# A change to a kernel

A Trainium2 kernel in raw Bass for eight cores. Each change is traced through the code before it is run; then its result is given, and at the end why.

## The inputs

From the reference program:

~~~python
D_MODEL = 2048
BATCH = 1
SEQ = 8192
DEPTH = 1
DEC_BATCH = 4
DEC_SEQ = 2048
HEAD_DIM = 128
N_HEADS_A = 8
N_KV_A = 2
N_HEADS_B = 8
D_A = N_HEADS_A * HEAD_DIM
D_KV_A = N_KV_A * HEAD_DIM
D_B = N_HEADS_B * HEAD_DIM
D_MIX = D_A + D_B
D_IN = D_A + 2 * D_KV_A + D_A + 4 * D_B
N_META = 16
GRID_W = 64
WIN_R_MAX = 8
WIN_C = 16
Q_BLOCK = 128
ROPE_THETA = 10000.0
EPS = 1e-6
def setup_inputs(seed: int = 0) -> dict:
    key = jax.random.key(seed)
    ks = jax.random.split(key, 12)
    f32 = jnp.float32
    return {
        "x_prompt": jax.random.normal(ks[0], (BATCH, SEQ, D_MODEL), f32),
        "x_sample": jax.random.normal(ks[1], (DEC_BATCH, DEC_SEQ, D_MODEL), f32),
        "meta_tokens": jax.random.normal(ks[2], (N_META, D_MODEL), f32),
        "norm_w": 1.0 + 0.02 * jax.random.normal(ks[3], (DEPTH, D_MODEL), f32),
        "w_in": jax.random.normal(ks[4], (DEPTH, D_MODEL, D_IN), f32) * D_MODEL ** -0.5,
        "q_norm_a": 1.0 + 0.02 * jax.random.normal(ks[5], (DEPTH, HEAD_DIM), f32),
        "k_norm_a": 1.0 + 0.02 * jax.random.normal(ks[6], (DEPTH, HEAD_DIM), f32),
        "q_norm_b": 1.0 + 0.02 * jax.random.normal(ks[7], (DEPTH, HEAD_DIM), f32),
        "k_norm_b": 1.0 + 0.02 * jax.random.normal(ks[8], (DEPTH, HEAD_DIM), f32),
        "rpb": 0.1 * jax.random.normal(ks[9], (DEPTH, N_HEADS_B, 2 * WIN_R_MAX - 1, 2 * WIN_C - 1), f32),
        "w_out": jax.random.normal(ks[10], (DEPTH, D_MIX, D_MODEL), f32) * D_MIX ** -0.5,
    }
~~~

## The kernel

This version passes the check below. Parts that the changes do not touch are left out, as marked.

~~~python
import contextlib
import numpy as np
import concourse.bass as bass
import concourse.mybir as mybir
from concourse.bass_utils import run_bass_kernel_spmd
F32 = mybir.dt.float32
BF16 = mybir.dt.bfloat16
ACT = mybir.ActivationFunctionType
ALU = mybir.AluOpType
AX = mybir.AxisListType
D = 2048
HD = 128
NEG = -30000.0
EPS = 1e-6
NCORES = 8
META = 12
G_QA, G_ZA, G_QB, G_KB, G_VB, G_ZB, G_OUT = 0, 6, 10, 14, 18, 22, 26
C_KV = 1024
SEQS = (
    {"tag": "p", "slots": 12, "own": 2, "nk": 64, "cls": (0, 1, 2, 2, 2, 2, 3, 4), "ncls": 5,
     "kts": [list(range(b, b + 5)) for b in range(8)]},
    {"tag": "s", "slots": 10, "own": 0, "nk": 16, "cls": (0, 1, 2, 2, 2, 2, 2, 2), "ncls": 3,
# ... lines 23 to 25 left out
    def __init__(self):
        self.steps, self.cnt, self.n = [], {}, {}
    def num(self, name):
        self.n[name] = self.n.get(name, 0) + 1
        return self.n[name] - 1
    def get(self, name):
        return self.cnt.get(name, 0)
    def add(self, kind, it, **incs):
        s = dict(it)
        s["kind"], s["at"] = kind, dict(self.cnt)
        for name, by in incs.items():
            self.cnt[name] = self.cnt.get(name, 0) + by
        self.steps.append(s)
def pipe(items, stages):
    n = len(items)
    for t in range(n + max(d for d, _ in stages)):
        for d, fn in stages:
            if 0 <= t - d < n:
                fn(items[t - d])
        yield
def vpos(seq, c):
    return (c + 51) % 64 if c < seq["nk"] else 64
def make_plan():
    P = Plan()
    groups = []
    for _ in SEQS:
        for hp in range(4):
# ... lines 53 to 56 left out
    def cast(g):
        P.add("cast", {"g": g}, dcast=16)
        cast_at[g] = P.get("dcast")
    hold = [True]
    def issue():
        if len(loaded) < len(groups):
            i = len(loaded) % (4 if len(loaded) < 4 else 2)
            g = groups[len(loaded)]
            P.add("wl", {"g": g, "slot": i, "cast": cast_at.get(g)}, **{f"dw{i}": 16})
            loaded.append((i, P.get(f"dw{i}")))
    used = [0]
    def next_w(g):
        while not hold[0] and len(loaded) < used[0] + 2 and len(loaded) < len(groups):
            issue()
        assert groups[used[0]] == g
        used[0] += 1
        return loaded[used[0] - 1]
# ... lines 74 to 76 left out
    def load(it):
        if it.get("src"):
            it["x"] = P.num("x")
            P.add("load", {**it, "bias_free": free["pr"][0]}, **{f"dxf{it['x'] % 2}": 16})
    def sq(it):
        if it.get("src"):
            P.add("sq", {**it, "pv_free": r_free[0]["pv"] if "vt" in it else P.get("pv")}, xst=3)
    def sc(it):
        if it.get("src"):
            P.add("sc", it, xb=1)
    def tr(it):
        if it.get("src"):
            it["pair"] = P.num("pair") % 2
            P.add("tr", it, xtr=1)
            it["xtr"] = P.get("xtr")
    def trev_a(it):
        if it.get("src"):
            P.add("trev", {**it, "chunks": (0, 8)})
            it["chunks"] = (8, 16)
    def trev(it):
        if it.get("src"):
            P.add("trev", {**it, "pfree": it.get("pfree", P.get("proj"))}, **{f"pr{it['pair']}": 1})
            xT[it["slot"]] = (f"pr{it['pair']}", P.get(f"pr{it['pair']}"))
    def pj(it):
        if it.get("first"):
            it["grp"]["w"] = next_w(it["grp"]["g"])
        it["pu"] = P.num("u") % 2
        P.add("pj", {**it, "w": it["grp"]["w"], "xT": xT.get(it.get("slot"))}, proj=1)
        it["proj"] = P.get("proj")
    def ev(it):
        pu = it["pu"]
        if it["what"] == "qk":
            it["k"] = P.num("k")
        if it["what"] == "z":
            P.add("zev", it, **{f"ev{pu}": 1})
        else:
            P.add("ev", it, **{f"ev{pu}": 1})
        it["ev"] = (f"ev{pu}", P.get(f"ev{pu}"))
    def rope(it):
        if it.get("rope"):
            it["r"] = P.num("rope") % 4
            it["bex_free"] = r_free[0]["bex"]
            P.add("rope", it, **{f"drope{it['r']}": 16})
            it["rope_at"] = P.get(f"drope{it['r']}")
    def kst(it):
        if it["what"] == "qk":
            P.add("kst", it, qst=4, qp={0: 1, 1: 4}.get(it["g"], 0))
            it["qst"], it["qp"] = P.get("qst"), P.get("qp")
    def qtok(it):
        if it["what"] == "qk":
            P.add("qtok", it, qr=1 if it["g"] == 0 else 0, qt=1)
    def qtr(it):
        if it["what"] == "qk":
            P.add("qtr", it, ttr=1)
            it["ttr"] = P.get("ttr")
    def qcp(it):
        if it["what"] == "qk":
            P.add("qcp", it, tcp=1)
    def kv(it):
        it["pu"] = P.num("u") % 2
        it["k"] = P.num("k")
        it["r_free"] = dict(r_free[0] if it["t"] < 13 else P.cnt)
        for name in ("sc", "pv", "xtr", "asc"):
            it["r_free"][name] = it["r_free"].get(name, 0)
        P.add("kv", {**it, "xT": xT[it["slot"]]}, proj=1)
        it["proj"] = P.get("proj")
    def vev(it):
        P.add("vev", it, vev=1)
        it["vev"] = P.get("vev")
    def kev(it):
        P.add("kev", it, **{f"ev{it['pu']}": 1})
        it["ev"] = (f"ev{it['pu']}", P.get(f"ev{it['pu']}"))
    marks = {"out": 0, "aproj": 0}
    r_free = [{}]
    free = {"sc": [0, 0], "pv": [0, 0], "xtr": [0, 0], "pr": [(0, 0), (0, 0)]}
    def bproj(seq, hp, by_tile=False):
        P.add("ones_b", {"hp": hp, "pv_at": P.get("pv")})
        own, n = seq["own"], seq["slots"]
        items = []
        for name, g, slots in (("KBT", G_KB, list(range(n)) + [META]), ("VBE", G_VB, list(range(n)) + [META]),
                               ("QTB", G_QB, range(own, own + 8)), ("ZGB", G_ZB, range(own, own + 8))):
            grp = {"g": g + hp}
            for i, slot in enumerate(slots):
                items.append({"dst": name, "slot": slot, "grp": grp, "first": i == 0, "hp": hp, "j": i if name[0] in "QZ" else slot,
                              "what": {"K": "qk", "Q": "qk", "V": "v", "Z": "z"}[name[0]], "g": {"K": 3, "Q": 2}.get(name[0], 0) if name[0] in "KQ" else None,
                              "sc_free": free["sc"][hp % 2], "pv_free": free["pv"][hp % 2], "xtr_free": free["xtr"][hp % 2]})
        if by_tile:
            n = seq["slots"] + 1
            items = [it for pair in zip(items[:n], items[n:2 * n]) for it in pair] + items[2 * n:]
            yield from pipe(items, [(6, qtr), (0, pj), (4, qtok), (1, ev), (1, kst), (6, qcp)])
            return
        yield from pipe(items, [(3, qtr), (0, pj), (1, ev), (1, kst), (2, qtok), (3, qcp)])
    def bias(seq, hp):
        P.add("bias", {"hp": hp, "tag": seq["tag"], "ncls": seq["ncls"], "pr": free["pr"][hp % 2], "out": marks["out"]}, **{f"dbias{hp % 2}": 16})
    def battn(seq, hp, gen, inside, after):
        items = [{"b": b, "hl": hl, "hp": hp, "cls": seq["cls"][b], "kts": [META] + seq["kts"][b], "q": b} for b in range(8) for hl in range(2)]
        ready = {"dbias": P.get(f"dbias{hp % 2}"), "tcp": P.get("tcp"), "z": (P.get("ev0"), P.get("ev1"))}
        pv0 = P.get("pv")
        for n, it in enumerate(items):
            it.update(ready)
            it["pv_free"] = pv0 + max(0, n - 2)
        def bs(it):
            it["pair"] = P.num("pair") % 2
            it["i"] = P.num("b")
            P.add("bs", it, sc=1)
            it["sc"] = P.get("sc")
        def badd(it):
            P.add("badd", it, **{f"pr{it['pair']}": 1})
            it["add"] = (f"pr{it['pair']}", P.get(f"pr{it['pair']}"))
        def bexp(it):
            P.add("bexp", it, bex=1)
            it["bex"] = P.get("bex")
        def bpv(it):
            P.add("bpv", it, pv=1)
            it["pv"] = P.get("pv")
        def bfin(it):
            P.add("bfin", it, rl=1, og=1)
        done = 0
        for n, _ in enumerate(pipe(items, [(0, bs), (0, badd), (0, bexp), (1, bpv), (1, bfin)])):
            want = min(inside, (n + 1) * inside // 16)
            for _ in range(want - done):
                next(gen, None)
            done = want
        for _ in range(after):
            next(gen, None)
        free["sc"][hp % 2], free["pv"][hp % 2] = P.get("sc"), P.get("pv")
        free["pr"][hp % 2] = (P.get("pr0"), P.get("pr1"))
        o = {"src": "ZGB", "hp": hp, "pair": P.num("pair") % 2, "pfree": marks["out"]}
        P.add("tr", {**o, "og": P.get("og")}, xtr=1)
        o["xtr"] = P.get("xtr")
        P.add("trev", o, **{f"pr{o['pair']}": 1})
        free["xtr"][hp % 2] = P.get("xtr")
    def kvphase(seq):
        nk = seq["nk"]
        items = []
        for t in range(nk + 1):
            it = {"t": t, "np": 128 if t < nk else 16, "what": "qk", "g": 1, "dst": "KAT", "tag": seq["tag"], "rope": (seq["tag"], t), "vt": vpos(seq, t)}
            if t == nk and seq["tag"] == "p":
                it.update(src=("p", META), slot=10 + t % 2, plain=True)
            elif t == nk:
                it["slot"] = META
            elif seq["tag"] == "p":
                it.update(src=("xall", t), slot=10 + t % 2, plain=True)
            elif t < 10:
                it["slot"] = t
            else:
                it.update(src=("rest", t - 10), slot=8 + t % 2)
            items.append(it)
        yield from pipe(items, [(0, load), (3, tr), (5, vev), (3, trev), (5, kev), (2, rope), (5, kst), (2, sc), (1, sq), (6, qtok),
                                (7, qtr), (7, qcp), (4, kv)])
    def aproj(seq):
        P.add("qrope", {"tag": seq["tag"]}, gq=1)
        items = []
        for what, g in (("qk", G_QA), ("z", G_ZA)):
            for hp in range(4):
                grp = {"g": g + hp}
                for j in range(8):
                    items.append({"dst": "QTA" if what == "qk" else "ZGA", "slot": seq["own"] + j, "j": j, "grp": grp, "first": j == 0, "hp": hp,
                                  "what": what, "g": 0, "tag": seq["tag"], "rope": False})
        yield from pipe(items, [(4, qtr), (0, pj), (1, ev), (3, qtok), (1, kst), (4, qcp)])
    def aattn(seq):
        nk = seq["nk"]
        begin = {"begin": {name: P.get(name) for name in ("tcp", "og", "ev0", "pr0", "pr1")}}
        units = []
        for h in range(8):
            for qc in range(2):
                for u in range(nk // 3 + 1):
                    units.append({"h": h, "qc": qc, "u": u, "cs": list(range(3 * u, min(3 * u + 3, nk + 1))), "nk": nk, "end": u == nk // 3, **begin})
        def score(it):
            it["i"] = P.num("a")
            it["tri"] = P.num("tri") % 2
            P.add("as", it, asc=1)
            it["asc"] = P.get("asc")
            P.add("aexp", it, **{f"tx{it['tri']}": 1})
            it["exp"] = (f"tx{it['tri']}", P.get(f"tx{it['tri']}"))
        def apv(it):
            P.add("apv", it, pv=1)
            if it["end"]:
                P.add("aoev", {**it, "pv": P.get("pv"), "e": P.num("oe") % 2}, oev=1, rl=1, og=1)
        todo = [g for g in groups[26:34] + groups[34:50] + groups[50:58] if g not in cast_at] if seq["tag"] == "p" else []
        for n, _ in enumerate(pipe(units, [(0, score), (2, apv)])):
            if todo and n % 11 == 1:
                cast(todo.pop(0))
        for h2 in range(4):
            o = {"src": "OGA", "h2": h2, "pair": P.num("pair") % 2}
            P.add("tr", {**o, "og": P.get("og")}, xtr=1)
            o["xtr"] = P.get("xtr")
            P.add("trev", {**o, "pv_at": P.get("pv")}, **{f"pr{o['pair']}": 1})
    def outproj(seq):
        ot = (P.get("pr0"), P.get("pr1"))
        items = []
        for n in range(8):
            grp = {"g": G_OUT + n}
            for j in range(8):
                items.append({"what": "out", "grp": grp, "first": j == 0, "j": j, "n": n, "tag": seq["tag"], "own": seq["own"], "ot": ot})
        def xres(it):
            it["y"] = P.num("y") % 4
            P.add("xres", it, **{f"dxr{it['y']}": 16})
            it["xres"] = P.get(f"dxr{it['y']}")
        def yst(it):
            P.add("yst", it, **{f"dout{it['y']}": 16})
        yield from pipe(items, [(4, ev), (4, yst), (0, xres), (3, pj)])
    def norms(seq, ticks=1):
        slots = list(range(seq["slots"])) + ([META] if seq["tag"] == "p" else [])
        items = [{"src": (seq["tag"], s), "slot": s, "pfree": marks["aproj"]} for s in slots]
        if ticks == 1:
            yield from pipe(items, [(0, load), (3, tr), (3, trev), (2, sc), (1, sq)])
        else:
            spread = [it if n == 0 else {} for it in items for n in range(ticks)]
            yield from pipe(spread, [(8, tr), (8, trev_a), (9, trev), (6, sc), (4, sq), (0, load)])
    for seq in SEQS:
        p = seq["tag"] == "p"
        gen = bproj(seq, 0, p)
        if p:
            for i, _ in enumerate(norms(seq)):
                if i == 6:
                    P.add("rpb", {}, dcr=16)
                if i == 8:
                    issue()
                    issue()
                    hold[0] = False
                if i >= 4:
                    next(gen)
                    next(gen)
        bias(seq, 0)
        for _ in gen:
            pass
        if p:
            P.add("wkv", {}, dwk=16)
            P.add("shift", {}, sh=4)
        n = seq["slots"] + 1
        for hp in range(3):
            bias(seq, hp + 1)
            gen = bproj(seq, hp + 1)
            battn(seq, hp, gen, 2 * n + 8, 2)
            for _ in gen:
                pass
            if p and hp == 1:
                P.add("wsc", {}, wsc=1)
        P.add("qrld", {"tag": seq["tag"], "row_free": P.get("proj")}, dqr=16)
        r_free[0] = dict(P.cnt)
        gen = kvphase(seq)
        battn(seq, 3, gen, 17, 0)
        for _ in gen:
            pass
        for _ in aproj(seq):
            pass
        marks["aproj"] = P.get("proj")
        aattn(seq)
        if seq["tag"] == "p":
            P.add("wkv", {}, dwk=16)
            gen = norms(SEQS[1], 4)
        else:
            gen = iter(())
        for _ in outproj(seq):
            next(gen, None)
        for _ in gen:
            pass
        marks["out"] = P.get("proj")
    return P
def build_program():
    P = make_plan()
    nc = bass.Bass("TRN2", target_bir_lowering=False)
    es = contextlib.ExitStack()
    def dram(name, shape, kind="ExternalInput", dt=F32):
        return nc.dram_tensor(name, list(shape), dt, kind=kind).ap()
# ... lines 343 to 350 left out
    wbf = nc.dram_tensor("wbf", [G_OUT + 8, 128, 16 * 256], BF16).ap()
# ... lines 352 to 356 left out
    with es:
        base = (nc.sbuf_base + 63) // 64 * 64
        cursor = [base]
        def place(name, shape, dt, offset=None):
            size = int(np.prod(shape[1:])) * (4 if dt == F32 else 2)
            if offset is None:
                offset = cursor[0]
                cursor[0] += (size + 31) // 32 * 32
            return nc.alloc_sbuf_tensor_at(name, list(shape), dt, offset=offset)
        def area(size):
            cursor[0] += (size + 31) // 32 * 32
            return cursor[0] - (size + 31) // 32 * 32
        identb = place("identb", [128, 128], BF16)
# ... lines 370 to 378 left out
        qt = [place(f"qt{i}", [128, 256], BF16) for i in range(2)]
# ... lines 380 to 382 left out
        QR = {"p": place("QRp", [128, 8, 2, 128], F32, o_xt), "s": place("QRs", [128, 8, 2, 128], F32, o_xt + 10 * 4096)}
        OTB = place("OTB", [128, 8, 1024], BF16)
        o_og = area(16384)
        OGA = place("OGA", [128, 8, 1024], BF16, o_og)
# ... lines 387 to 391 left out
        QTA = place("QTA", [128, 8, 1024], BF16, o_x)
        PT = [place(f"PT{i}", [128, 1536], BF16, o_x + 16384 + 3072 * i) for i in range(3)]
        PTB = [place(f"PTB{i}", [128, 768], BF16, o_x + 16384 + 1536 * i) for i in range(3)]
        o_r = area(66656)
        KAT = place("KAT", [128, 2, 8208], BF16, o_r)
        VAE = place("VAE", [128, 65, 2, 130], BF16, o_r + 32832)
        KBT = [place(f"KBT{i}", [128, 2, 13 * 128], BF16, o_r + 21760 * i) for i in range(2)]
        VBE = [place(f"VBE{i}", [128, 13, 2, 130], BF16, o_r + 21760 * i + 6656) for i in range(2)]
        QTB = [place(f"QTB{i}", [128, 2, 1024], BF16, o_r + 21760 * i + 13440) for i in range(2)]
        ZGB = [place(f"ZGB{i}", [128, 8, 256], BF16, o_r + 21760 * i + 17536) for i in range(2)]
        BIAS = [place("BIAS0", [128, 5, 2, 768], BF16, o_x), place("BIAS1", [128, 5, 2, 768], BF16, o_r + 43520)]
        OTA = place("OTA", [128, 8, 1024], BF16, o_r + 43520)
# ... lines 404 to 411 left out
        SB = [place(f"SB{i}", [128, 768], F32, o_g + 3072 * i) for i in range(2)]
        SB3 = [place(f"SB3_{i}", [128, 768], F32, o_r + 3584 + 3072 * i) for i in range(2)]
        PTB3 = [place(f"PTB3_{i}", [128, 768], BF16, o_r + 9728 + 1536 * i) for i in range(3)]
        OE = [place(f"OE{i}", [128, 2, 2, 129], F32, o_g + 2112 * i) for i in range(2)]
# ... lines 416 to 418 left out
        psA = es.enter_context(nc.psum_tensor("psA", [128, 6, 512], F32))
        psB = es.enter_context(nc.psum_tensor("psB", [128, 2, 512], F32))
        names = ["dcast", "dcr", "sh", "wsc", "dqr", "gq", "dc", "dcp", "ini", "iniA", "dwk", "xst", "xb", "xtr", "pr0", "pr1", "tx0", "tx1", "proj", "ev0", "ev1", "vev", "qst", "qp", "qr",
                 "qt", "ttr", "tcp", "sc", "bex", "pv", "rl", "og", "asc", "oev"]
        names += [f"{n}{i}" for n in ("dxf", "dbias") for i in range(2)] + [f"{n}{i}" for n in ("drope", "dxr", "dout", "dw") for i in range(4)]
        sem = {n: es.enter_context(nc.semaphore(n)) for n in names}
        class Engine:
            def __init__(self, e):
                self.e, self.passed = e, {}
            def wait_ge(self, name, value):
                if value > self.passed.get(name, 0):
                    self.passed[name] = value
                    self.e.wait_ge(sem[name], value)
        def proj_bank(pu):
            return psA[:, 5, :] if pu == 0 else psB[:, 0, :]
        def pair_bf(p):
            return psA[:, 2 * p:2 * p + 2, :].bitcast(BF16).rearrange("p a n -> p (a n)")
        def pair_f(p):
            return psA[:, 2 * p:2 * p + 2, :].rearrange("p a n -> p (a n)")
        psT = psB[:, 1, :].bitcast(BF16)
        psOB = psA[:, 4, 0:129]
        def pso(j):
            return psB[:, j // 2, (j % 2) * 256:(j % 2) * 256 + 129]
        def heads(t):
            return t.rearrange("p (h d) -> p h d", h=2)
        def rows(s):
            name, t = s["src"]
            src = {"xall": xall, "rest": xrest, "p": xloc["p"], "s": xloc["s"]}[name]
            return src[t * 128:(t + 1) * 128, :]
        def qk_dst(s):
            if s["dst"] == "KAT":
                return KAT[:, :, s["t"] * 128:s["t"] * 128 + s["np"]]
            j = s["j"]
            if s["dst"] == "QTA":
                return QTA[:, 2 * s["hp"]:2 * s["hp"] + 2, j * 128:(j + 1) * 128]
            return (KBT if s["dst"] == "KBT" else QTB)[s["hp"] % 2][:, :, j * 128:(j + 1) * 128]
        def sync_program():
# ... lines 456 to 458 left out
            for s in P.steps:
# ... lines 460 to 470 left out
                elif kind == "qrld":
                    sp.wait_ge("proj", s["row_free"])
                    SP.dma_start(out=QR[s["tag"]][:], in_=ropes[s["tag"] + "q"][0:8, :, :, :].rearrange("j p a d -> p j a d")).then_inc(sem["dqr"], 16)
                elif kind == "rope":
# ... lines 475 to 480 left out
                elif kind == "xres":
                    y, j, n = s["y"], s["j"], s["n"]
                    sp.wait_ge("qt", at("qt"))
                    sp.wait_ge("og", at("og"))
                    sp.wait_ge("ev0", at("ev0"))
                    sp.wait_ge("ev1", at("ev1"))
# ... lines 487 to 490 left out
        def pool_program():
            po, POOL = Engine(nc.gpsimd), nc.gpsimd
            POOL.dma_start(out=identb[:], in_=identd[:, :]).then_inc(sem["dcp"], 16)
            for s in P.steps:
                at = lambda n: s["at"].get(n, 0)
                kind = s["kind"]
                if kind == "wl":
                    po.wait_ge("proj", at("proj"))
                    src = w_grp
                    if s["cast"]:
                        po.wait_ge("dcast", s["cast"])
                        src = wbf
                    POOL.dma_start(out=ws[s["slot"]][:].rearrange("p c n -> p (c n)"), in_=src[s["g"], :, :]).then_inc(sem[f"dw{s['slot']}"], 16)
                elif kind == "cast":
                    po.wait_ge("asc", at("asc"))
# ... lines 506 to 510 left out
                elif kind == "bias":
# ... lines 512 to 514 left out
                    po.wait_ge("xb", at("xb"))
                    po.wait_ge("proj", s["out"])
                    po.wait_ge("sh", 4 if hp == 1 else 0)
                    dst = BIAS[hp % 2][:].rearrange("p c h n -> p (c h n)")[:, 0:s["ncls"] * 1536]
                    POOL.dma_start(out=dst, in_=biases[s["tag"]][hp, :, :, :].rearrange("p c n -> p (c n)")).then_inc(sem[f"dbias{hp % 2}"], 16)
                elif kind == "kst" and s["g"] == 0:
                    k, b = s["k"] % 3, s["k"] % 2
# ... lines 522 to 524 left out
                    sv = rq[:, s["j"], 1, :].rearrange("p (a s d) -> p a s d", a=2, s=2)
                    po.wait_ge(*s["ev"])
                    po.wait_ge("qt", s["k"] - 1)
                    po.wait_ge("gq", at("gq"))
                    for h2 in range(2):
                        POOL.tensor_tensor(out=ov[:, :, :, h2, :], in0=xv[:, :, :, 1 - h2, :],
# ... lines 531 to 533 left out
                elif kind == "kst" and s["g"] == 1:
                    k, b, q0 = s["k"] % 3, s["k"] % 2, at("qp")
                    rt = rope_t[s["r"]]
                    po.wait_ge(*s["ev"])
                    po.wait_ge("qt", s["k"] - 1)
                    po.wait_ge("bex", s["bex_free"])
                    POOL.tensor_tensor(out=heads(wxg[b][:]), in0=heads(wk[k][:]), in1=gt[:, s["g"], :].unsqueeze(1).broadcast_to([128, 2, 128]),
# ... lines 541 to 546 left out
                    for h2 in range(2):
                        ins = POOL.tensor_tensor(out=ov[:, :, :, h2, :], in0=xv[:, :, :, 1 - h2, :],
                                                 in1=sv[:, :, h2, :].unsqueeze(1).broadcast_to([128, 2, 2, 32]), op=ALU.mult)
                    ins.then_inc(sem["qp"], 1)
                    POOL.tensor_tensor(out=heads(wt1[b][:]), in0=heads(wxg[b][:]), in1=rt[:, 0, :].unsqueeze(1).broadcast_to([128, 2, 128]),
                                       op=ALU.mult).then_inc(sem["qp"], 1)
                    po.wait_ge("qp", q0 + 3)
                    POOL.tensor_tensor(out=wt1[b][:], in0=wt1[b][:], in1=wt2[b][:], op=ALU.add).then_inc(sem["qp"], 1)
        def act_program():
            ac, ACTE = Engine(nc.scalar), nc.scalar
            ac.wait_ge("ini", 5)
            ACTE.activation(out=negc[:], in_=negc[:], func=ACT.Ln, scale=128.0).then_inc(sem["iniA"], 1)
            ac.wait_ge("iniA", 1)
            ACTE.activation(out=negc[:], in_=negc[:], func=ACT.Exp, scale=0.5).then_inc(sem["iniA"], 1)
            for s in P.steps:
                at = lambda n: s["at"].get(n, 0)
                kind = s["kind"]
                if kind == "sq":
                    x, i = s["x"], s["x"] % 2
                    ac.wait_ge(f"dxf{i}", 16 * (x // 2 + 1))
                    ac.wait_ge("xtr", at("xtr"))
                    ac.wait_ge("pv", s["pv_free"])
                    ACTE.activation(out=xb[i][:], in_=xf[i][:], func=ACT.Square, accum_out=st[i][:, 0:1]).then_inc(sem["xst"], 1)
                    ac.wait_ge("xst", 3 * x + 1)
                    ACTE.activation(out=st[i][:, 1:2], in_=st[i][:, 0:1], func=ACT.Ln, scale=1.0 / D, bias=epst[:]).then_inc(sem["xst"], 1)
                    ac.wait_ge("xst", 3 * x + 2)
                    ACTE.activation(out=st[i][:, 2:3], in_=st[i][:, 1:2], func=ACT.Exp, scale=-0.5).then_inc(sem["xst"], 1)
                elif kind == "kev":
                    k = s["k"]
                    ac.wait_ge("vev", s["vev"])
                    ac.wait_ge("qt", k - 2)
                    ACTE.copy(out=wk[k % 3][:], in_=proj_bank(s["pu"])[:, 0:256]).then_inc(sem[f"ev{s['pu']}"], 1)
                elif kind == "kst":
                    k, q0 = s["k"] % 3, at("qst")
                    w = wst[s["k"] % 4]
                    ac.wait_ge(*s["ev"])
                    ac.wait_ge("qt", s["k"] - 3)
                    for h in range(2):
                        hs = slice(h * 128, (h + 1) * 128)
                        ACTE.activation(out=junk[:, hs], in_=wk[k][:, hs], func=ACT.Square, accum_out=w[:, h:h + 1]).then_inc(sem["qst"], 1)
                    ac.wait_ge("qst", q0 + 2)
                    ACTE.activation(out=w[:, 2:4], in_=w[:, 0:2], func=ACT.Ln, scale=1.0 / HD, bias=epst[:]).then_inc(sem["qst"], 1)
                    ac.wait_ge("qst", q0 + 3)
                    ACTE.activation(out=w[:, 4:6], in_=w[:, 2:4], func=ACT.Exp, scale=-0.5).then_inc(sem["qst"], 1)
                elif kind == "zev":
                    ac.wait_ge("proj", s["proj"])
                    if s["dst"] == "ZGB":
                        ac.wait_ge("xtr", s["xtr_free"])
                        dst = ZGB[s["hp"] % 2][:, s["j"], :]
                    else:
                        ac.wait_ge("xtr", at("xtr"))
                        dst = OGA[:, s["j"], s["hp"] * 256:(s["hp"] + 1) * 256]
                    ACTE.activation(out=dst, in_=proj_bank(s["pu"])[:, 0:256], func=ACT.Silu).then_inc(sem[f"ev{s['pu']}"], 1)
                elif kind == "bexp":
                    n = 128 * len(s["kts"])
                    ac.wait_ge(*s["add"])
                    ac.wait_ge("sh", 4)
                    ac.wait_ge("pv", s["pv_free"])
                    ac.wait_ge("xtr", at("xtr"))
                    ACTE.activation(out=(PTB3 if s["hp"] == 3 else PTB)[s["i"] % 3][:, 0:n], in_=(SB3 if s["hp"] == 3 else SB)[s["i"] % 2][:, 0:n], func=ACT.Exp, bias=negc[:, 1:2]).then_inc(sem["bex"], 1)
                elif kind == "aexp":
                    p = s["i"] % 3
                    ac.wait_ge("asc", s["asc"])
                    ac.wait_ge("pv", at("pv"))
                    ac.wait_ge("xtr", at("xtr"))
                    tri, n = s["tri"], len(s["cs"]) - s["end"]
                    ins = ACTE.activation(out=PT[p][:, 0:512 * n].rearrange("p (a n) -> p a n", a=n), in_=psA[:, 3 * tri:3 * tri + n, :], func=ACT.Exp,
                                          bias=negc[:, 0:1])
                    if s["end"]:
                        ins = ACTE.activation(out=PT[p][:16, 512 * n:512 * n + 512], in_=psA[:16, 3 * tri + n, :], func=ACT.Exp, bias=negc[:16, 0:1])
                    ins.then_inc(sem[f"tx{tri}"], 1)
                elif kind == "yst":
                    y, j, n = s["y"], s["j"], s["n"]
                    ac.wait_ge(*s["ev"])
                    dst = yout[0 if s["tag"] == "p" else 1, j * 128:(j + 1) * 128, n * 256:(n + 1) * 256]
                    ACTE.dma_start(out=dst, in_=ysb[y][:]).then_inc(sem[f"dout{y}"], 16)
        def dve_program():
            dv, DVE = Engine(nc.vector), nc.vector
# ... lines 625 to 634 left out
            sc = float(HD) ** -0.5
            DVE.tensor_scalar(out=gt[:, 0, :], in0=gt[:, 0, :], scalar1=sc, scalar2=None, op0=ALU.mult).then_inc(ini, 1)
            DVE.tensor_scalar(out=gt[:, 2, :], in0=gt[:, 2, :], scalar1=sc, scalar2=None, op0=ALU.mult).then_inc(ini, 1)
            dv.wait_ge("ini", N_INI)
            for s in P.steps:
                at = lambda n: s["at"].get(n, 0)
                kind = s["kind"]
                if kind == "sc":
                    i = s["x"] % 2
                    dv.wait_ge("xst", 3 * s["x"] + 3)
                    DVE.tensor_scalar(out=xb[i][:], in0=xf[i][:], scalar1=st[i][:, 2:3], scalar2=None, op0=ALU.mult).then_inc(sem["xb"], 1)
                elif kind == "shift":
                    sh = sem["sh"]
                    dv.wait_ge("dcr", 16)
                    DVE.tensor_reduce(out=gmx[:, 4:5], in_=rpbt[:], axis=AX.X, op=ALU.max).then_inc(sh, 1)
                    dv.wait_ge("sh", 1)
                    DVE.tensor_scalar(out=gmx[:, 5:6], in0=gmx[:, 4:5], scalar1=0.0, scalar2=None, op0=ALU.max).then_inc(sh, 1)
                    dv.wait_ge("iniA", 2)
                    dv.wait_ge("sh", 2)
                    DVE.tensor_tensor(out=negc[:, 1:2], in0=negc[:, 1:2], in1=gmx[:, 5:6], op=ALU.add).then_inc(sh, 1)
                    dv.wait_ge("sh", 3)
                    DVE.tensor_scalar(out=negc[:], in0=negc[:], scalar1=-1.0, scalar2=None, op0=ALU.mult).then_inc(sh, 1)
                elif kind == "wsc":
                    dv.wait_ge("dwk", at("dwk"))
                    for c in range(16):
                        ins = DVE.tensor_scalar(out=wkv[:, c, :], in0=wkv[:, c, :], scalar1=normw[:, c:c + 1], scalar2=None, op0=ALU.mult)
                    ins.then_inc(sem["wsc"], 1)
                elif kind == "qrope":
                    gq = sem["gq"]
# ... lines 664 to 668 left out
                    for h2 in range(2):
                        ins = DVE.tensor_tensor(out=sv[:, :, :, h2, :], in0=sv[:, :, :, h2, :],
                                                in1=gv[:, :, 1 - h2, :].unsqueeze(1).broadcast_to([128, 8, 2, 32]), op=ALU.mult)
                    ins.then_inc(gq, 1)
                elif kind == "trev":
                    dv.wait_ge("xtr", s["xtr"])
                    pr = sem[f"pr{s['pair']}"]
                    if s["src"] == "ZGB":
                        dv.wait_ge("proj", s["pfree"])
                        DVE.tensor_copy(out=OTB[:, 2 * s["hp"]:2 * s["hp"] + 2, :].rearrange("p h t -> p (h t)"), in_=pair_bf(s["pair"])).then_inc(pr, 1)
                    elif s["src"] == "OGA":
                        dv.wait_ge("pv", s["pv_at"])
                        DVE.tensor_copy(out=OTA[:, 2 * s["h2"]:2 * s["h2"] + 2, :].rearrange("p h t -> p (h t)"), in_=pair_bf(s["pair"])).then_inc(pr, 1)
                    elif s.get("plain"):
                        dv.wait_ge("proj", s["pfree"])
                        DVE.tensor_copy(out=xnT[:, s["slot"], :, :].rearrange("p c t -> p (c t)"), in_=pair_bf(s["pair"])).then_inc(pr, 1)
                    else:
                        c0, c1 = s.get("chunks", (0, 16))
                        dv.wait_ge("proj", s.get("pfree", 0))
                        ins = DVE.tensor_tensor(out=xnT[:, s["slot"], c0:c1, :], in0=pair_bf(s["pair"]).rearrange("p (c t) -> p c t", c=16)[:, c0:c1, :],
                                                in1=normw[:, c0:c1].unsqueeze(2).broadcast_to([128, c1 - c0, 128]), op=ALU.mult)
                        if c1 == 16:
                            ins.then_inc(pr, 1)
                elif kind == "ones_b":
                    if s["hp"] < 2:
                        dv.wait_ge("pv", s["pv_at"])
                        DVE.memset(VBE[s["hp"]][:, :, :, 128:129], 1.0)
                elif kind == "ev":
                    src = proj_bank(s["pu"])[:, 0:256]
                    done = sem[f"ev{s['pu']}"]
                    dv.wait_ge("proj", s["proj"])
                    if s["what"] == "qk":
                        dv.wait_ge("qt", s["k"] - 2)
                        DVE.tensor_copy(out=wk[s["k"] % 3][:], in_=src).then_inc(done, 1)
                    elif s["what"] == "v":
                        dv.wait_ge("pv", s["pv_free"])
                        DVE.tensor_copy(out=VBE[s["hp"] % 2][:, s["slot"], :, 0:128], in_=heads(src)).then_inc(done, 1)
                    else:
                        y = s["y"]
                        dv.wait_ge(f"dxr{y}", s["xres"])
                        dv.wait_ge(f"dout{y}", at(f"dout{y}"))
                        DVE.tensor_tensor(out=ysb[y][:], in0=src, in1=xres[y][:], op=ALU.add).then_inc(done, 1)
                elif kind == "vev":
                    m = s["np"]
                    dv.wait_ge("proj", s["proj"])
                    dv.wait_ge("pv", s["r_free"]["pv"])
                    dv.wait_ge("xtr", s["r_free"]["xtr"])
                    DVE.memset(VAE[:m, s["vt"], :, 128:129], 1.0)
                    DVE.tensor_copy(out=VAE[:m, s["vt"], :, 0:128], in_=heads(proj_bank(s["pu"])[:m, 256:512])).then_inc(sem["vev"], 1)
                elif kind == "qtok":
                    k = s["k"]
# ... lines 720 to 723 left out
                    if s["g"] > 1:
                        for h in range(2):
                            hs = slice(h * 128, (h + 1) * 128)
                            ins = DVE.scalar_tensor_tensor(out=q[:, hs], in0=wk[k % 3][:, hs], scalar=w[:, 4 + h:5 + h], in1=gt[:, s["g"], :],
                                                           op0=ALU.mult, op1=ALU.mult)
                        ins.then_inc(sem["qt"], 1)
                        continue
                    dv.wait_ge("qp", s["qp"])
                    if s["g"] == 0:
                        DVE.tensor_tensor(out=wt1[b][:], in0=wt1[b][:], in1=wt2[b][:], op=ALU.add).then_inc(sem["qr"], 1)
                        dv.wait_ge("qr", at("qr") + 1)
                    DVE.tensor_tensor(out=heads(q[:]), in0=heads(wt1[b][:]), in1=rs, op=ALU.mult).then_inc(sem["qt"], 1)
                elif kind == "qcp":
                    dv.wait_ge("ttr", s["ttr"])
                    if s["dst"] in ("KBT", "QTB"):
                        dv.wait_ge("sc", s["sc_free"])
                        dv.wait_ge("pv", s["pv_free"])
                    elif s["dst"] == "KAT":
                        dv.wait_ge("sc", s["r_free"]["sc"])
                        dv.wait_ge("pv", s["r_free"]["pv"])
                        dv.wait_ge("xtr", s["r_free"]["xtr"])
                    else:
                        dv.wait_ge("xtr", at("xtr"))
                    m = s.get("np", 128)
                    DVE.tensor_copy(out=qk_dst(s), in_=heads(psT[:, 0:256])[:, :, 0:m]).then_inc(sem["tcp"], 1)
                elif kind == "badd":
                    n, i = 128 * len(s["kts"]), s["i"]
                    dv.wait_ge("sc", s["sc"])
                    dv.wait_ge(f"dbias{s['hp'] % 2}", s["dbias"])
                    dv.wait_ge("bex", i - 1)
                    for y in range(4):
                        dv.wait_ge(f"dout{y}", at(f"dout{y}"))
                    DVE.tensor_tensor(out=(SB3 if s["hp"] == 3 else SB)[i % 2][:, 0:n], in0=pair_f(s["pair"])[:, 0:n], in1=BIAS[s["hp"] % 2][:, s["cls"], s["hl"], 0:n],
                                      op=ALU.add).then_inc(sem[f"pr{s['pair']}"], 1)
                elif kind == "bfin":
                    z = ZGB[s["hp"] % 2][:, s["b"], s["hl"] * 128:(s["hl"] + 1) * 128]
                    dv.wait_ge("pv", s["pv"])
                    dv.wait_ge("ev0", s["z"][0])
                    dv.wait_ge("ev1", s["z"][1])
                    dv.wait_ge("og", at("og"))
                    DVE.reciprocal(out=rl[:, 0:1], in_=psOB[:, 128:129]).then_inc(sem["rl"], 1)
                    dv.wait_ge("rl", at("rl") + 1)
                    DVE.scalar_tensor_tensor(out=z, in0=psOB[:, 0:128], scalar=rl[:, 0:1], in1=z, op0=ALU.mult, op1=ALU.mult).then_inc(sem["og"], 1)
                elif kind == "aoev":
                    o = OE[s["e"]]
                    dv.wait_ge("pv", s["pv"])
                    dv.wait_ge("qp", at("qp"))
                    dv.wait_ge("ev0", at("ev0"))
                    dv.wait_ge("ev1", at("ev1"))
                    DVE.tensor_copy(out=o[:], in_=psB[:].rearrange("p a (b c) -> p a b c", b=2)[:, :, :, 0:129]).then_inc(sem["oev"], 1)
                    dv.wait_ge("oev", at("oev") + 1)
                    dv.wait_ge("og", at("og"))
                    DVE.reciprocal(out=rl[:].rearrange("p (a b c) -> p a b c", a=2, b=2), in_=o[:, :, :, 128:129]).then_inc(sem["rl"], 1)
                    dv.wait_ge("rl", at("rl") + 1)
                    for j in range(4):
                        z = OGA[:, s["qc"] * 4 + j, s["h"] * 128:(s["h"] + 1) * 128]
                        ins = DVE.scalar_tensor_tensor(out=z, in0=o[:, j // 2, j % 2, 0:128], scalar=rl[:, j:j + 1], in1=z, op0=ALU.mult, op1=ALU.mult)
                    ins.then_inc(sem["og"], 1)
        def pe_program():
            pe, PE = Engine(nc.tensor), nc.tensor
            pe.wait_ge("dcp", 16)
            for s in P.steps:
                at = lambda n: s["at"].get(n, 0)
                kind = s["kind"]
                if kind == "tr":
# ... lines 789 to 792 left out
                    if s["src"] in ("ZGB", "OGA"):
                        pe.wait_ge("og", s["og"])
                    else:
                        pe.wait_ge("xb", s["x"] + 1)
                    for c in range(16):
# ... lines 798 to 804 left out
                        ins = PE.transpose(out=pair_bf(p)[:, c * 128:(c + 1) * 128], in_=blk, identity=identb[:])
                    ins.then_inc(sem["xtr"], 1)
                elif kind in ("pj", "kv"):
                    pu = s["pu"]
                    pe.wait_ge(f"ev{pu}", at(f"ev{pu}"))
                    pe.wait_ge("tx1" if pu == 0 else "oev", at("tx1") if pu == 0 else at("oev"))
                    if kind == "kv":
                        pe.wait_ge("dwk", at("dwk"))
# ... lines 813 to 815 left out
                    else:
                        slot, ready = s["w"]
                        pe.wait_ge(f"dw{slot}", ready)
                        w, n = ws[slot], 256
                        if s["what"] == "out":
                            pe.wait_ge("pr0", s["ot"][0])
                            pe.wait_ge("pr1", s["ot"][1])
                        else:
                            pe.wait_ge(*s["xT"])
                    for c in range(16):
                        if s["what"] == "out":
                            lhs = (OTA if c < 8 else OTB)[:, c % 8, s["j"] * 128:(s["j"] + 1) * 128]
                        else:
                            lhs = xnT[:, s["slot"], c, :]
                        ins = PE.matmul(proj_bank(pu)[:, 0:n], lhsT=lhs, rhs=w[:, c, :], start=(c == 0), stop=(c == 15))
                    ins.then_inc(sem["proj"], 1)
                elif kind == "qtr":
                    pe.wait_ge("qt", s["k"] + 1)
                    pe.wait_ge("tcp", at("tcp"))
                    pe.wait_ge("oev", at("oev"))
                    for h in range(2):
                        ins = PE.transpose(out=psT[:, h * 128:(h + 1) * 128], in_=qt[s["k"] % 2][:, h * 128:(h + 1) * 128], identity=identb[:])
                    ins.then_inc(sem["ttr"], 1)
                elif kind == "bs":
                    p, hl, b, i = s["pair"], s["hl"], s["b"], s["hp"] % 2
                    pe.wait_ge(f"pr{p}", at(f"pr{p}"))
                    pe.wait_ge("tx0", at("tx0"))
                    pe.wait_ge("tx1", at("tx1"))
                    pe.wait_ge("tcp", s["tcp"])
                    for n, kt in enumerate(s["kts"]):
                        ins = PE.matmul(pair_f(p)[:, n * 128:(n + 1) * 128], lhsT=KBT[i][:, hl, kt * 128:(kt + 1) * 128],
                                        rhs=QTB[i][:, hl, b * 128:(b + 1) * 128], start=True, stop=True)
                    ins.then_inc(sem["sc"], 1)
                elif kind == "bpv":
                    hl, i, pt = s["hl"], s["hp"] % 2, (PTB3 if s["hp"] == 3 else PTB)[s["i"] % 3]
                    pe.wait_ge("bex", s["bex"])
                    pe.wait_ge("og", at("og"))
                    pe.wait_ge("tx1", at("tx1"))
                    pe.wait_ge("ev0", s["z"][0])
                    pe.wait_ge("ev1", s["z"][1])
                    last = len(s["kts"]) - 1
                    for n, kt in enumerate(s["kts"]):
                        ins = PE.matmul(psOB, lhsT=pt[:, n * 128:(n + 1) * 128], rhs=VBE[i][:, kt, hl, 0:129], start=(n == 0), stop=(n == last))
                    ins.then_inc(sem["pv"], 1)
                elif kind == "as":
                    p, g, begin = s["tri"], s["h"] // 4, s["begin"]
                    pe.wait_ge(f"tx{p}", at(f"tx{p}"))
                    pe.wait_ge("tcp", begin["tcp"])
                    pe.wait_ge("og", begin["og"])
                    pe.wait_ge("ev0", begin["ev0"])
                    pe.wait_ge("pr0", begin["pr0"])
                    pe.wait_ge("pr1", begin["pr1"])
                    for i, c in enumerate(s["cs"]):
                        m = 128 if c < s["nk"] else 16
                        ins = PE.matmul(psA[:m, 3 * p + i, :], lhsT=KAT[:, g, c * 128:c * 128 + m], rhs=QTA[:, s["h"], s["qc"] * 512:(s["qc"] + 1) * 512],
                                        start=True, stop=True)
                    ins.then_inc(sem["asc"], 1)
                elif kind == "apv":
                    g, pt = s["h"] // 4, PT[s["i"] % 3]
                    pe.wait_ge(*s["exp"])
                    if s["u"] == 0:
                        pe.wait_ge("oev", at("oev"))
                        pe.wait_ge("ev1", at("ev1"))
                        pe.wait_ge("tcp", at("tcp"))
                    for i, c in enumerate(s["cs"]):
                        m = 128 if c < s["nk"] else 16
                        for j in range(4):
                            ins = PE.matmul(pso(j), lhsT=pt[:m, i * 512 + j * 128:i * 512 + (j + 1) * 128], rhs=VAE[:m, vpos(s, c), g, 0:129],
                                            start=(s["u"] == 0 and i == 0 and j % 2 == 0), stop=s["end"], skip_group_check=True)
                    ins.then_inc(sem["pv"], 1)
        sync_program()
        pool_program()
# ... lines 888 to 891 left out
N_INI = 7
def _rope_tables(rows, cols):
    half = 64
    inv = (10000.0 ** (-np.arange(0, half, 2, dtype=np.float32) / half)).astype(np.float32)
    ar = rows.astype(np.float32)[:, None] * inv[None, :]
    ac = cols.astype(np.float32)[:, None] * inv[None, :]
    cr, sr, cc, sc = np.cos(ar), np.sin(ar), np.cos(ac), np.sin(ac)
    C = np.concatenate([cr, cr, cc, cc], axis=1)
    S = np.concatenate([-sr, sr, -sc, sc], axis=1)
    return np.stack([C, S], axis=1).astype(np.float32)
def _tile_rope(T):
    p = np.arange(128)
    return _rope_tables(2 * T + p // 64, p % 64)
def _meta_rope():
    r = np.zeros((128,), np.int64) - 1
    c = np.arange(128) % 16
    return _rope_tables(r, c)
def _tables(tag, rows, tiles, copied, rpb):
    seq = SEQS[0] if tag == "p" else SEQS[1]
# ... lines 911 to 913 left out
    for b in range(8):
        if seq["cls"].index(seq["cls"][b]) != b:
            continue
        T = tiles[seq["own"] + b]
# ... lines 918 to 929 left out
_NC_CACHE = {}
def kernel(x_prompt, x_sample, meta_tokens, norm_w, w_in, q_norm_a, k_norm_a, q_norm_b, k_norm_b, rpb, w_out):
# ... lines 932 to 943 left out
    def tile(xs, t):
        return xs[t * 128:(t + 1) * 128]
# ... lines 946 to 975 left out
    for i in range(NCORES):
# ... lines 977 to 979 left out
        for j in range(8):
            T = 15 - j if hi else j
# ... lines 982 to 984 left out
~~~

## The check

Each version is built for the chip and then run in the instruction-level simulator with its race detector on. The run must end, and the outputs must be finite and agree with the reference within bounds. A version can fail by a data race, a semaphore race, a deadlock, NaN or inf, wrong values, a read of memory that it has not written, or a refusal by the build. The simulator fills memory that was never written with NaN and refuses most reads of bytes that still belong to an earlier tile. The race detector takes semaphore waits and drains, with what follows from them, as order. Queue order serves between TensorE's matmuls and transposes, except in the row-tile case below; on another engine it does not order a compute instruction's write after an earlier compute instruction's read, whatever the distance. It also counts as data races, when nothing orders them, two engines on one PSUM bank and 32-partition quadrant, reads included; two matmuls from different row tiles of one tiling mode into one bank and quadrant; and two Pool instructions in which different Q7 cores both read or both write the same 16 partitions, the cores being counted from each operand's start partition. A wait on an engine's compute instruction covers its earlier compute instructions. Most reads of SBUF or PSUM bytes last written under another tensor's name are refused, padding included.

## Change 1, to the kernel above

~~~diff
--- before.py
+++ after.py
@@ -435,7 +435,8 @@
             return psA[:, 2 * p:2 * p + 2, :].bitcast(BF16).rearrange("p a n -> p (a n)")
         def pair_f(p):
             return psA[:, 2 * p:2 * p + 2, :].rearrange("p a n -> p (a n)")
-        psT = psB[:, 1, :].bitcast(BF16)
+        def psT(k):
+            return psB[:, 1, :].bitcast(BF16)[:, (k % 2) * 256:(k % 2) * 256 + 256]
         psOB = psA[:, 4, 0:129]
         def pso(j):
             return psB[:, j // 2, (j % 2) * 256:(j % 2) * 256 + 129]
@@ -745,7 +746,7 @@
                     else:
                         dv.wait_ge("xtr", at("xtr"))
                     m = s.get("np", 128)
-                    DVE.tensor_copy(out=qk_dst(s), in_=heads(psT[:, 0:256])[:, :, 0:m]).then_inc(sem["tcp"], 1)
+                    DVE.tensor_copy(out=qk_dst(s), in_=heads(psT(s["k"]))[:, :, 0:m]).then_inc(sem["tcp"], 1)
                 elif kind == "badd":
                     n, i = 128 * len(s["kts"]), s["i"]
                     dv.wait_ge("sc", s["sc"])
@@ -831,10 +832,10 @@
                     ins.then_inc(sem["proj"], 1)
                 elif kind == "qtr":
                     pe.wait_ge("qt", s["k"] + 1)
-                    pe.wait_ge("tcp", at("tcp"))
+                    pe.wait_ge("tcp", s["k"] - 1)
                     pe.wait_ge("oev", at("oev"))
                     for h in range(2):
-                        ins = PE.transpose(out=psT[:, h * 128:(h + 1) * 128], in_=qt[s["k"] % 2][:, h * 128:(h + 1) * 128], identity=identb[:])
+                        ins = PE.transpose(out=psT(s["k"])[:, h * 128:(h + 1) * 128], in_=qt[s["k"] % 2][:, h * 128:(h + 1) * 128], identity=identb[:])
                     ins.then_inc(sem["ttr"], 1)
                 elif kind == "bs":
                     p, hl, b, i = s["pair"], s["hl"], s["b"], s["hp"] % 2
~~~

### Trace

1. The hunks in order.
 - Hunk 1: `psT` becomes a function of k, giving bf16 columns 0-255 or 256-511 of `psB[:, 1, :]`.
 - Hunk 2: `qcp` (VectorE) reads `psT(s["k"])` instead of columns 0-255.
 - Hunk 3: `qtr` (TensorE) waits `tcp` for `s["k"] - 1` instead of `at("tcp")`, and transposes into `psT(s["k"])`.

2. Hunk 1, size and legality. `psB` is [128, 2, 512] fp32, so `psB[:, 1, :]` is 2 KiB per partition, one bank. As bf16 it has 1024 columns. Even k takes bytes 0-511 and odd k takes bytes 512-1023. Each transpose writes 128 unit-step bf16 elements starting on a 4-byte boundary, so every pair fills one aligned word. VectorE may read bf16 from PSUM. Nothing is out of bounds. Both halves remain in the same bank, and all 128 partitions put them in the same four quadrants.

3. Hunk 2, index agreement. `ev` or `kv` numbers k in item order, and `qtr` and `qcp` run in item order with one increment of `tcp` per k. So `qcp` k raises `tcp` to k+1 and reads the half that `qtr` k wrote, after `ttr`. `heads` of 256 columns gives [128, 2, 128], cut to `0:m`. The values agree.

4. Hunk 3, bytes of one half. `qtr` k overwrites the half last read by `qcp` k-2, which raises `tcp` to k-1. k=0 and k=1 wait for -1 and 0, which `wait_ge` skips; k=2 waits for 1; k=20 waits for 19. Same-byte reuse closes on `pe.wait_ge("tcp", s["k"] - 1)`. The old `at("tcp")` was k, because `qcp` k-1 is added before `qtr` k, so the new wait leaves `qcp` k-1 outside.

5. Can `qtr` k then write the bank while `qcp` k-1 reads its other half? The remaining wait is `qt` >= k+1, which `qtok` k on VectorE raises. It would cover `qcp` k-1 if that copy came earlier on VectorE. In the ordinary `bproj`, the stages are `(3, qtr), (0, pj), (1, ev), (1, kst), (2, qtok), (3, qcp)`. At tick t, `qtok` handles item t-2, then `qcp` handles item t-3. Take k=5 as item 5: tick 7 adds `qtok` 5, then `qcp` 4; tick 8 begins with `qtr` 5. So `qtok` 5 is before `qcp` 4, and its increment does not cover that copy.

6. Other waits on TensorE before `qtr` 5. At tick 7, `qtr` 4 waits `qt` >= 5, older still, and `pj` 7 waits for the evacuation of item 5, added at tick 6. Its `xT` wait is on an older `trev`. `oev` moves only in `aattn`. None reaches `qcp` 4. In `battn` the generator gets 34 ticks over 16 turns, two or three at a time, so adjacent ticks with no `bs` or `bpv` between them do occur; the leftover ticks run bare too.

7. The first phase, `by_tile`: K items sit two ticks apart, with `(4, qtok)` ahead of `(6, qcp)`. K item k has index 2k: tick 2k+4 adds `qtok` k, `ev` of item 2k+3, then `qcp` k-1; `qtr` k opens tick 2k+6. The `pj` at tick 2k+5 waits for the `ev` of item 2k+3, which also precedes `qcp` k-1. The `tr` of `norms` lies between, and part of its code is left out; its printed `xb` wait reaches only an `sc` added before gen tick 2k+4. The exposure is already there on the printed lines, and step 5 stands without them.

8. `kvphase` has `(6, qtok), (7, qtr), (7, qcp)`: `qtok` k is again added one tick ahead of `qtr` k. Within that earlier tick it precedes `qcp` k-1, so the pattern repeats. `aproj`, with `(4, qtr)`, `(3, qtok)` and `(4, qcp)`, repeats it too.

9. Does disjointness of the halves help? The Trainium skill's PSUM page says a TensorE write and a VectorE read of one bank and quadrant collide even at disjoint columns, and that synchronisation is to go by bank and quadrant. The check counts this pair as a data race. The suspicion is followed to a failure.

10. Deadlock and semaphores: the new wait is weaker than the old one and asks for increments added earlier, and `tcp` is still raised only by VectorE in order. No new cycle or ambiguous wait appears.

11. Forecast: values and bounds hold, but transpose k and copy k-1 meet in bank 1 of `psB` with no order between them, in every phase that pipelines consecutive keys. The race detector should report a PSUM bank conflict, most likely in the first projections.

Verdict before the run: it fails with a data race (chance of passing: 3 in 100).

### Result

The version failed with a data race.

~~~text
PsumBankConflict: PSUM bank conflict (core 0): PE WRITE(psB) and the earlier DVE READ(psB) both use PSUM bank 7, partitions 0-31, and nothing orders them: the earlier instruction is DVE instruction #30 and engine PE is only synchronized with DVE instructions through #29.
Prior Instruction I-7682 : DVE TensorCopy out=[dt.bfloat16@KBT0_82_set:[[3328, 128], [1664, 2], [1, 128]]] in=[dt.bfloat16@psB_set+1024:[[2048, 128], [1, 256]]]  update:S[tcp]++1
Current Instruction I-12986 :  PE Matmult out=[dt.bfloat16@psB_set+1280:[[2048, 128], [1, 128]]] in=[dt.bfloat16@identb_43_set:[[128, 128], [1, 128]], dt.bfloat16@qt1_58_set:[[256, 128], [1, 128]]] start_tensor_calc=True stop_tensor_calc=True is_transpose=True tile_size=(128, 128) tile_position=(0, 0) 
~~~

## Why change 1 failed

Another version passed the same check. Against the failing version (the hunks that bear on the fault; 7 others are left out):

~~~diff
--- before.py
+++ after.py
@@ -435,8 +442,8 @@
             return psA[:, 2 * p:2 * p + 2, :].bitcast(BF16).rearrange("p a n -> p (a n)")
         def pair_f(p):
             return psA[:, 2 * p:2 * p + 2, :].rearrange("p a n -> p (a n)")
-        def psT(k):
-            return psB[:, 1, :].bitcast(BF16)[:, (k % 2) * 256:(k % 2) * 256 + 256]
+        def psT(s):
+            return (psA[:, 4, :] if s["dst"] == "QTA" and s["j"] % 2 == 0 else psB[:, 1, :]).bitcast(BF16)
         psOB = psA[:, 4, 0:129]
         def pso(j):
             return psB[:, j // 2, (j % 2) * 256:(j % 2) * 256 + 129]
@@ -746,7 +757,7 @@
                     else:
                         dv.wait_ge("xtr", at("xtr"))
                     m = s.get("np", 128)
-                    DVE.tensor_copy(out=qk_dst(s), in_=heads(psT(s["k"]))[:, :, 0:m]).then_inc(sem["tcp"], 1)
+                    DVE.tensor_copy(out=qk_dst(s), in_=heads(psT(s)[:, 0:256])[:, :, 0:m]).then_inc(sem["tcp"], 1)
                 elif kind == "badd":
                     n, i = 128 * len(s["kts"]), s["i"]
                     dv.wait_ge("sc", s["sc"])
@@ -832,10 +843,11 @@
                     ins.then_inc(sem["proj"], 1)
                 elif kind == "qtr":
                     pe.wait_ge("qt", s["k"] + 1)
-                    pe.wait_ge("tcp", s["k"] - 1)
+                    pe.wait_ge("tcp", s["k"] - 1 if s["dst"] == "QTA" else s["k"])
+                    pe.wait_ge("og", at("og") if s["dst"] == "QTA" else 0)
                     pe.wait_ge("oev", at("oev"))
                     for h in range(2):
-                        ins = PE.transpose(out=psT(s["k"])[:, h * 128:(h + 1) * 128], in_=qt[s["k"] % 2][:, h * 128:(h + 1) * 128], identity=identb[:])
+                        ins = PE.transpose(out=psT(s)[:, h * 128:(h + 1) * 128], in_=qt[s["k"] % 2][:, h * 128:(h + 1) * 128], identity=identb[:])
                     ins.then_inc(sem["ttr"], 1)
                 elif kind == "bs":
                     p, hl, b, i = s["pair"], s["hl"], s["b"], s["hp"] % 2
~~~

The rule is that TensorE and VectorE must not use one PSUM bank and 32-partition quadrant unordered; the check and the Trainium skill's PSUM page both state it. Change 1's `psT(k)` splits a single bank into byte halves, and `pe.wait_ge("tcp", s["k"] - 1)` covers only `qcp` k-2.

The message names the pair. The DVE copy reads `psB_set+1024` into the start of `KBT0`, which is slot 0, `qcp` 0. The transpose reads `qt1` and writes `psB_set+1280`, the odd half, so it is `qtr` 1, whose wait for 0 is skipped. Bank 7 is `psB[:, 1, :]`, after the six banks of `psA`. In the `by_tile` pipe, tick 6 adds `qtok` 1, the `ev` of item 5, then `qcp` 0. Tick 7's `pj` waits for that `ev`, likely #29. `qtr` 1 opens tick 8 without waiting for #30. In the original kernel, `at("tcp")` demanded 1 here.

The repair restores a wait for k except on `QTA`. There `psT(s)` alternates `psA[:, 4, :]` with `psB[:, 1, :]`, so k-1 is in another bank, and the `og` wait orders bank 4 after `bfin`'s reads. This is a cure. A run on the chip would go wrong whenever the accesses overlap: the PSUM page reports an error status and wrong reads, even at disjoint columns.

The trace in hindsight. The forecast was right. The 34 ticks of step 6 are those of the first sequence; the second gets 30, one or two at a time. Step 5 decided it by showing that `qtok` k, whose increment is the latest VectorE one that `qtr` k waits for, precedes `qcp` k-1; step 9 supplied the bank rule. Step 7 gives the reported place: with k=1 its formulas yield ticks 6, 7 and 8, matching the message. Its doubt about the left-out part of `tr` is settled there, since PE was synchronised only through #29. The last step's guess of the first projections is confirmed by `KBT0`. The races of steps 5 and 8 in ordinary `bproj`, `kvphase` and `aproj` were not run to a report.

To carry over. When a wait is loosened because a PSUM buffer is split in two, check that the halves lie in different banks. If they share one and a 32-partition quadrant of it, the TensorE write must still wait for the VectorE read of the other half, and a semaphore raised by an earlier VectorE instruction does not cover that read.
